# Moving the rounding copy of the third weight chunk from the scalar engine to the vector engine around the layer norm

A Trainium2 kernel in raw Bass, reviewed for correctness before it was run.

## The reference

~~~python
import math
import jax, jax.numpy as jnp
from jax import lax
import numpy as np
D_MODEL = 2048
BATCH = 1
SEQ = 256
DEPTH = 2
N_A_LAYERS = DEPTH // 2
N_B_LAYERS = DEPTH - N_A_LAYERS
RWKV_HEAD = 64
RWKV_HEADS = D_MODEL // RWKV_HEAD
D_DECAY_LORA = max(32, int(round(1.8 * D_MODEL ** 0.5 / 32)) * 32)
D_AAA_LORA = max(32, int(round(1.8 * D_MODEL ** 0.5 / 32)) * 32)
D_GATE_LORA = max(32, int(round(0.6 * D_MODEL ** 0.8 / 32)) * 32)
GN_EPS = 64e-5
MOBA_HEAD_DIM = 128
MOBA_HEADS = D_MODEL // MOBA_HEAD_DIM
MOBA_BLOCK = 256
MOBA_TOPK = 3
MOBA_Q_CHUNK = 32
NEG = -1e30
D_FF = ((8 * D_MODEL // 3 + 255) // 256) * 256
ALPHA = (2 * DEPTH) ** 0.25
BETA = (8 * DEPTH) ** -0.25
LN_EPS = 1e-5
kernel_name = "yoco_rwkv7_moba_deepnorm"
def _layernorm(x, w, b):
    xf = x.astype(jnp.float32)
    mu = jnp.mean(xf, axis=-1, keepdims=True)
    var = jnp.mean(jnp.square(xf - mu), axis=-1, keepdims=True)
    y = (xf - mu) * lax.rsqrt(var + LN_EPS)
    return (y * w + b).astype(x.dtype)
def _swiglu(x, w_gate, w_up, w_down):
    return (jax.nn.silu(x @ w_gate) * (x @ w_up)) @ w_down
def _rwkv7_step(state, inp):
    r_t, w_t, k_t, v_t, a_t, b_t = inp
    sa = jnp.einsum('bhij,bhj->bhi', state, a_t)
    state = (state * w_t[:, :, None, :]
             + sa[..., None] * b_t[:, :, None, :]
             + v_t[..., None] * k_t[:, :, None, :])
    y = jnp.einsum('bhij,bhj->bhi', state, r_t)
    return state, y
def _rwkv7_scan(r, w, k, v, a, b):
    B, S, H, N = r.shape
    seq = tuple(jnp.moveaxis(t.astype(jnp.float32), 1, 0) for t in (r, w, k, v, a, b))
    state0 = jnp.zeros((B, H, N, N), jnp.float32)
    _, y = lax.scan(_rwkv7_step, state0, seq)
    return jnp.moveaxis(y, 0, 1)
def _rwkv7_time_mix(x, mix, w_r, w_k, w_v, w_o, w0, w1, w2, a0, a1, a2,
                    g1, g2, k_k, k_a, r_k, lnx_w, lnx_b):
    B, S, C = x.shape
    H, N = RWKV_HEADS, RWKV_HEAD
    x_prev = jnp.pad(x, ((0, 0), (1, 0), (0, 0)))[:, :-1]
    xx = x_prev - x
    xr = x + xx * mix[0]
    xw = x + xx * mix[1]
    xk = x + xx * mix[2]
    xv = x + xx * mix[3]
    xa = x + xx * mix[4]
    xg = x + xx * mix[5]
    r = xr @ w_r
    k = xk @ w_k
    v = xv @ w_v
    w_log = -jax.nn.softplus(-(w0 + jnp.tanh(xw @ w1) @ w2)) - 0.5
    decay = jnp.exp(-jnp.exp(w_log.astype(jnp.float32)))
    a = jax.nn.sigmoid(a0 + (xa @ a1) @ a2)
    g = jax.nn.sigmoid(xg @ g1) @ g2
    kk = (k * k_k).astype(jnp.float32).reshape(B, S, H, N)
    kk = kk / jnp.maximum(jnp.sqrt(jnp.sum(kk * kk, axis=-1, keepdims=True)), 1e-12)
    k = k * (1.0 + (a - 1.0) * k_a)
    rh = r.reshape(B, S, H, N).astype(jnp.float32)
    kh = k.reshape(B, S, H, N).astype(jnp.float32)
    vh = v.reshape(B, S, H, N).astype(jnp.float32)
    ah = a.reshape(B, S, H, N).astype(jnp.float32)
    y = _rwkv7_scan(rh, decay.reshape(B, S, H, N), kh, vh, -kk, kk * ah)
    mu = jnp.mean(y, axis=-1, keepdims=True)
    var = jnp.mean(jnp.square(y - mu), axis=-1, keepdims=True)
    yn = ((y - mu) * lax.rsqrt(var + GN_EPS)).reshape(B, S, C) * lnx_w + lnx_b
    bonus = (jnp.sum(rh * kh * r_k, axis=-1, keepdims=True) * vh).reshape(B, S, C)
    return ((yn + bonus).astype(x.dtype) * g) @ w_o
def _shared_kv(h, kv_w_k, kv_w_v):
    B, S, C = h.shape
    H, Dh, BLK = MOBA_HEADS, MOBA_HEAD_DIM, MOBA_BLOCK
    n_blocks = -(-S // BLK)
    pad = n_blocks * BLK - S
    k = (h @ kv_w_k).reshape(B, S, H, Dh).transpose(0, 2, 1, 3)
    v = (h @ kv_w_v).reshape(B, S, H, Dh).transpose(0, 2, 1, 3)
    k_pad = jnp.pad(k, ((0, 0), (0, 0), (0, pad), (0, 0)))
    v_pad = jnp.pad(v, ((0, 0), (0, 0), (0, pad), (0, 0)))
    k_mean = jnp.mean(k_pad.reshape(B, H, n_blocks, BLK, Dh).astype(jnp.float32),
                      axis=3).astype(h.dtype)
    return k_pad, v_pad, k_mean
def _moba_attention(x, w_q, w_o, k_pad, v_pad, k_mean):
    B, S, C = x.shape
    H, Dh, BLK, QC = MOBA_HEADS, MOBA_HEAD_DIM, MOBA_BLOCK, MOBA_Q_CHUNK
    n_blocks = k_pad.shape[2] // BLK
    top_k = max(1, min(MOBA_TOPK, n_blocks - 1))
    scale = Dh ** -0.5
    q = (x @ w_q).reshape(B, S, H, Dh).transpose(0, 2, 1, 3)
    k_blocks = k_pad.reshape(B, H, n_blocks, BLK, Dh)
    v_blocks = v_pad.reshape(B, H, n_blocks, BLK, Dh)
    b_ix = jnp.arange(B)[:, None, None, None]
    h_ix = jnp.arange(H)[None, :, None, None]
    def chunk(c):
        t0 = c * QC
        blk = t0 // BLK
        q_c = lax.dynamic_slice_in_dim(q, t0, QC, axis=2)
        gate = jnp.einsum('bhqd,bhnd->bhqn', q_c, k_mean).astype(jnp.float32)
        gate = jnp.where(jnp.arange(n_blocks) < blk, gate, NEG)
        _, sel = lax.top_k(gate, top_k)
        sel_valid = sel < blk
        k_sel = k_blocks[b_ix, h_ix, sel]
        v_sel = v_blocks[b_ix, h_ix, sel]
        s_sel = jnp.einsum('bhqd,bhqnkd->bhqnk', q_c, k_sel).astype(jnp.float32) * scale
        s_sel = jnp.where(sel_valid[..., None], s_sel, NEG).reshape(B, H, QC, top_k * BLK)
        k_own = lax.dynamic_slice_in_dim(k_pad, blk * BLK, BLK, axis=2)
        v_own = lax.dynamic_slice_in_dim(v_pad, blk * BLK, BLK, axis=2)
        s_own = jnp.einsum('bhqd,bhkd->bhqk', q_c, k_own).astype(jnp.float32) * scale
        q_pos = t0 + jnp.arange(QC)
        k_pos = blk * BLK + jnp.arange(BLK)
        s_own = jnp.where(k_pos[None, :] <= q_pos[:, None], s_own, NEG)
        p = jax.nn.softmax(jnp.concatenate([s_sel, s_own], axis=-1), axis=-1).astype(x.dtype)
        p_sel = p[..., :top_k * BLK].reshape(B, H, QC, top_k, BLK)
        p_own = p[..., top_k * BLK:]
        return (jnp.einsum('bhqnk,bhqnkd->bhqd', p_sel, v_sel)
                + jnp.einsum('bhqk,bhkd->bhqd', p_own, v_own))
    out = lax.map(chunk, jnp.arange(S // QC))
    out = out.transpose(1, 0, 3, 2, 4).reshape(B, S, H * Dh)
    return out @ w_o
def setup_inputs(seed: int = 0) -> dict:
    key = jax.random.key(seed)
    ks = iter(jax.random.split(key, 40))
    f32 = jnp.float32
    D, F, H, N = D_MODEL, D_FF, RWKV_HEADS, RWKV_HEAD
    A, Bn = N_A_LAYERS, N_B_LAYERS
    HD = MOBA_HEADS * MOBA_HEAD_DIM
    def dense(shape, fan_in, scale=1.0):
        return jax.random.normal(next(ks), shape, f32) * (scale * fan_in ** -0.5)
    def noise(shape, s):
        return jax.random.normal(next(ks), shape, f32) * s
    ratio = jnp.arange(D, dtype=f32) / (D - 1)
    w0_base = -6.0 + 5.0 * ratio ** 0.85 + 0.5
    return {
        "x": jax.random.normal(next(ks), (BATCH, SEQ, D), f32),
        "a_mix": jax.random.uniform(next(ks), (A, 6, D), f32, 0.1, 0.9),
        "a_w_r": dense((A, D, D), D),
        "a_w_k": dense((A, D, D), D),
        "a_w_v": dense((A, D, D), D),
        "a_w_o": dense((A, D, D), D, BETA),
        "a_w0": w0_base[None, :] + noise((A, D), 0.1),
        "a_w1": dense((A, D, D_DECAY_LORA), D, 0.1),
        "a_w2": dense((A, D_DECAY_LORA, D), D_DECAY_LORA, 0.1),
        "a_a0": noise((A, D), 0.1),
        "a_a1": dense((A, D, D_AAA_LORA), D, 0.1),
        "a_a2": dense((A, D_AAA_LORA, D), D_AAA_LORA, 0.1),
        "a_g1": dense((A, D, D_GATE_LORA), D),
        "a_g2": dense((A, D_GATE_LORA, D), D_GATE_LORA),
        "a_k_k": 0.85 + noise((A, D), 0.02),
        "a_k_a": 1.0 + noise((A, D), 0.02),
        "a_r_k": -0.04 + noise((A, H, N), 0.02),
        "a_lnx_w": 1.0 + noise((A, D), 0.02),
        "a_lnx_b": noise((A, D), 0.02),
        "kv_w_k": dense((D, HD), D),
        "kv_w_v": dense((D, HD), D),
        "b_w_q": dense((Bn, D, HD), D),
        "b_w_o": dense((Bn, HD, D), HD, BETA),
        "ffn_w_gate": dense((DEPTH, D, F), D),
        "ffn_w_up": dense((DEPTH, D, F), D),
        "ffn_w_down": dense((DEPTH, F, D), F, BETA),
        "ln1_w": 1.0 + noise((DEPTH, D), 0.02),
        "ln1_b": noise((DEPTH, D), 0.02),
        "ln2_w": 1.0 + noise((DEPTH, D), 0.02),
        "ln2_b": noise((DEPTH, D), 0.02),
    }
def reference(x, a_mix, a_w_r, a_w_k, a_w_v, a_w_o, a_w0, a_w1, a_w2, a_a0, a_a1, a_a2,
              a_g1, a_g2, a_k_k, a_k_a, a_r_k, a_lnx_w, a_lnx_b, kv_w_k, kv_w_v,
              b_w_q, b_w_o, ffn_w_gate, ffn_w_up, ffn_w_down, ln1_w, ln1_b, ln2_w, ln2_b):
    h = x
    k_pad = v_pad = k_mean = None
    for layer in range(DEPTH):
        if layer < N_A_LAYERS:
            i = layer
            mixed = _rwkv7_time_mix(h, a_mix[i], a_w_r[i], a_w_k[i], a_w_v[i], a_w_o[i],
                                    a_w0[i], a_w1[i], a_w2[i], a_a0[i], a_a1[i], a_a2[i],
                                    a_g1[i], a_g2[i], a_k_k[i], a_k_a[i], a_r_k[i],
                                    a_lnx_w[i], a_lnx_b[i])
        else:
            j = layer - N_A_LAYERS
            mixed = _moba_attention(h, b_w_q[j], b_w_o[j], k_pad, v_pad, k_mean)
        h = _layernorm(ALPHA * h + mixed, ln1_w[layer], ln1_b[layer])
        h = _layernorm(ALPHA * h + _swiglu(h, ffn_w_gate[layer], ffn_w_up[layer], ffn_w_down[layer]),
                       ln2_w[layer], ln2_b[layer])
        if layer == N_A_LAYERS - 1:
            k_pad, v_pad, k_mean = _shared_kv(h, kv_w_k, kv_w_v)
    return h
_drawn_inputs = setup_inputs
def setup_inputs(seed=0):
    import zlib
    import numpy as np
    out = dict(_drawn_inputs(seed))
    spreads = {}
    factors = {'a_w1': 8.0,
     'a_w2': 8.0,
     'a_a0': 5.771,
     'a_a1': 8.0,
     'a_a2': 8.0,
     'a_k_k': 8.0,
     'a_k_a': 8.0,
     'a_r_k': 7.811,
     'a_lnx_w': 8.0,
     'a_lnx_b': 8.0}
    for name, (base, spread) in spreads.items():
        noise = np.random.default_rng([zlib.crc32(name.encode()), seed]).standard_normal(out[name].shape)
        drawn = base * np.exp(spread * noise) if base else spread * noise
        out[name] = __import__('jax').numpy.asarray(drawn.astype(out[name].dtype))
    for name, factor in factors.items():
        out[name] = (out[name] * factor).astype(out[name].dtype)
    return out
~~~

## The kernel before

This version passed the check below.

Parts that the change does not touch are left out, as marked.

~~~python
from contextlib import ExitStack
import numpy as np
import concourse.bass as bass
from concourse import mybir
F32 = mybir.dt.float32
F32R = mybir.dt.float32r
ALU = mybir.AluOpType
ACT = mybir.ActivationFunctionType
AX = mybir.AxisListType
P = 128
D = 2048
T = 256
TT = T // P
KT = D // P
NB = 512
NJ = D // NB
FF = 5632
FT = FF // P
FB = FF // NB
KC = 2
RING = 4
PLAIN = 2
SOLID = 2
FK = 4
FU = FK * 2
CJ = KT // KC
CF = FT // KC
LR = 96
LG = 256
HD = 64
CHUNK = 64
PAIRS = D // P
GROUPS = PAIRS // 2
EARLY = GROUPS // 2
LATE = GROUPS - EARLY
TURNS = [("value", 4), ("value", 5), ("gate", 0), ("gate", 1), ("value", 6), ("value", 7)] + [("gate", g) for g in range(2, GROUPS)]
UNITS = {"value": KT * TT, "gate": 2 * TT}
SOME = {"sums": 2, "state1": 1, "inner3": 1, "outer3": 1, "outer4": 2, "inner5": 3, "outer5": 4}
FILL = (
# ... lines 40 to 48 left out
WHOLE = 4
ZOUT = [(0, ch) for ch in range(WHOLE, 7)] + [(1, ch) for ch in range(7)] + [(0, 7), (1, 7)]
ZMADE = {4: 1, 5: 2, 6: 3, 0: 4, 1: 5, 2: 6, 3: 7, 7: 8}
STEPS = 8
KEPT = 4
OUT = [(0, ch) for ch in range(5)] + [(1, 0), (0, 5)] + [(1, ch) for ch in range(1, 6)] + [(0, 6), (0, 7), (1, 6), (1, 7)]
LEVELS = 6
RING2 = KT // 2
LORA_BANKS = (4, 2, 6)
XPIECES = (0, 2, 4, 6, 8, 12, 16)
NX = len(XPIECES) - 1
PIECES = (0, 2, 4, 8, 12, 16)
NP = len(PIECES) - 1
HEADS = 16
DEPTH = 2
ALPHA = float((2 * DEPTH) ** 0.25)
LN_EPS = 1e-5
GN_EPS = 64e-5
NEG = -1e30
SCALE = float(P) ** -0.5
DECAY = float(np.exp(-0.5))
C_ID, C_TI, C_IND, C_I64, C_LM, C_AR, C_CAP = np.cumsum(
    [0, P, P, 2, CHUNK, LEVELS * CHUNK, 2 * CHUNK]).tolist()
C_END = C_CAP + 3 * P
# ... lines 73 to 94 left out
PH = {}
# ... lines 96 to 102 left out
CHUNKS = _c
LANDED = {PH[n][0] + RING + e: e for n in ("up0", "kvq", "up1") for e in range(PLAIN)}
# ... lines 105 to 119 left out
def trunk(nc, x, rows, rwkv_rows, lora, w, consts, ln_rows, y):
    with ExitStack() as ctx:
        def sem(name):
            return ctx.enter_context(nc.semaphore(name))
        def sb(name, shape, dt=F32, stack=ctx):
            return stack.enter_context(nc.sbuf_tensor(name, shape, dt))
# ... lines 126 to 135 left out
        pad_ring = sb("pad_ring", [P, 176])
        raw = sb("raw", [P, RING, KC, NB])
        with ExitStack() as early:
            rec2 = sb("rec2", [P, 8192], stack=early)
        whi = sb("whi", [P, RING, KC, NB], F32R)
        wlo = sb("wlo", [P, RING, KC, NB], F32R)
        with ExitStack() as early:
# ... lines 143 to 156 left out
        ps = ctx.enter_context(nc.psum_tensor("ps", [P, 8, NB], F32))
# ... lines 158 to 164 left out
        KB = 256
        K_ = carve(big, 0, TT, D)
        L_ = carve(big, 16 * KB, TT, D)
# ... lines 168 to 171 left out
        R_ = carve(big, 40 * KB, TT, D)
        KN_ = carve(big, 56 * KB, TT, D)
        A_ = carve(big, 72 * KB, TT, D)
        xT = carve(big, 88 * KB, KT, T + 1)
        V_ = carve(big, 88 * KB, TT, D)
        xxT = carve(big, 104 * KB + KB // 2, KT, T)
        LK = big[:, 16 * KB:96 * KB].rearrange("p (n x) -> p n x", n=2)
# ... lines 179 to 201 left out
        G = [tmp(place, 8 * 4 * CHUNK).rearrange("p (l x t n h c) -> p l x t n h c", l=2, x=2, t=TT, n=2, h=2) for place in ("rec2", "a2t")]
        RI = [tmp(place, 2, 4, 3, CHUNK) for place in ("rec2", "a2t")]
        XT = [tmp(place, 2, 4 * CHUNK) for place in ("rec2", "a2t")]
        X, Z, XS = tmp("rec2", 2, 4 * CHUNK), tmp("rec2", 2, 4 * CHUNK), tmp("rec2", 4 * CHUNK)
        BK = tmp("rec2", 2, 2, TT, P)
        UHW = tmp("a2t", 2, 4, 2, CHUNK)
        MQ = tmp("a2t", 2, 3, P)
        S = tmp("a2t", 2, 3, CHUNK)
        PC = carve(pad_ring, 0, 3, 2, 4)
# ... lines 211 to 213 left out
        E = carve(big, 36 * KB, 2, TT, 2 * P)
        BH = (A_, K_)
        rk = carve(big, 32 * KB, NB)
        ntmp = carve(big, 36 * KB, TT, NB)
        zf = carve(big, 104 * KB + KB // 2, WHOLE * KC, T)
        rawf = raw[:].rearrange("p s k n -> p s (k n)").rearrange("p s (k n) -> p s k n", k=FK)
        H = carve(common, 0, TT, D)
        Zn = carve(common, 16 * KB, TT, D)
# ... lines 222 to 224 left out
        wb_last = carve(a2t, 0, 2, D)
        land = carve(big, 88 * KB, PLAIN, KC, NB)
        spare = alo.rearrange("p (s k m) t -> p s k (m t)", s=RING, k=KC)
        done = carve(held, 0, TT, D)
# ... lines 229 to 235 left out
        QKT = [carve(big, (100 + 4 * n) * KB, 2, 4 * P) for n in range(2)]
        Sm = [carve(big, (108 + 3 * n) * KB, 2, 3 * P) for n in range(2)]
        PT = [carve(big, (114 + 3 * n) * KB, 2, 3 * P) for n in range(2)]
        cap = carve(big, 120 * KB, 3 * P)
        raw_landed = [sem(f"raw_landed{s}") for s in range(RING)]
        hi_done, split_done, chunk_used = sem("hi_done"), sem("split_done"), sem("chunk_used")
        bank_free = [sem("bank_free0"), sem("bank_free1")]
        x_in = [sem(f"x_in{b}") for b in range(NX)]
# ... lines 244 to 283 left out
        def _(sp):
            def chunk(c, s, src):
                if not isinstance(c, int) or c >= RING:
                    sp.wait_ge(split_done, c - (RING - 1))
                sp.dma_start(raw[:, s], src.rearrange("(k p) n -> p k n", p=P)).then_inc(raw_landed[s], 16)
            def stream(c0, mats, kt, col):
                for n, m in enumerate(mats):
# ... lines 291 to 293 left out
            def stream_first(c0, m, done):
                for ch in range(CJ):
                    rows = m[ch * KC * P:(ch + 1) * KC * P, 0:NB]
                    if c0 + ch in LANDED:
                        s = ch % RING
                        sp.wait_ge(raw_landed[s], (c0 // RING + 1) * 16)
                        sp.wait_ge(chunk_used, done)
                        sp.dma_start(land[:, ch - RING], rows.rearrange("(k p) n -> p k n", p=P)).then_inc(raw_landed[s], 16)
                    else:
                        chunk(c0 + ch, ch % RING, rows)
            def stream_next(c0, m, cs):
                for ch in range(CJ):
                    rows = m[ch * KC * P:(ch + 1) * KC * P, cs]
                    if ch < PLAIN:
                        sp.wait_ge(chunk_used, c0 - CJ + ch + 1)
                        sp.wait_ge(raw_landed[ch], ((c0 + ch) // RING) * 16)
                        sp.dma_start(raw[:, ch], rows.rearrange("(k p) n -> p k n", p=P)).then_inc(raw_landed[ch], 16)
                    else:
                        chunk(c0 + ch, ch % RING, rows)
# ... lines 313 to 354 left out
            for g in range(WHOLE):
                sp.wait_ge(fill_used, LATE * KT // FK - RING + g + 1)
                sp.dma_start(raw[:, g], w["o"][g * KC * P:(g + 1) * KC * P, 0:NB].rearrange("(k p) n -> p k n", p=P)).then_inc(fill_landed[g], 16)
            for e, (b, ch) in enumerate(ZOUT):
                if e < RING:
# ... lines 360 to 508 left out
        def _(pe):
            mm, tr = nc.tensor.matmul, nc.tensor.transpose
            def chunk(c, ch, parity, kt, hi, lo):
                s = (ch + (CF * parity if kt == FT else 0)) % RING
                pe.wait_ge(split_done, c + (ch + 1))
                for k2 in range(KC):
                    k = ch * KC + k2
                    for t in range(TT):
                        o, tok = ps[:, 2 * parity + t, :], slice(t * P, (t + 1) * P)
                        mm(o, hi[:, k, tok], whi[:, s, k2, :], start=(k == 0), stop=False)
                        mm(o, hi[:, k, tok], wlo[:, s, k2, :], start=False, stop=False)
                        last = mm(o, lo[:, k, tok], whi[:, s, k2, :], start=False, stop=(k == kt - 1))
                last.then_inc(chunk_used, 1)
            def job(c, u, parity, kt, hi, lo):
# ... lines 523 to 525 left out
            def last_job(c, u, kt, hi, lo):
# ... lines 527 to 531 left out
                for t in range(TT):
                    tok = slice(t * P, (t + 1) * P)
                    for ch in range(per - kept, per):
                        s = (ch + (CF if kt == FT else 0)) % RING
                        wh, wl = (held_hi[ch - per + kept], held_lo[ch - per + kept]) if ch < per - RING else (whi[:, s], wlo[:, s])
                        if t == 0:
                            pe.wait_ge(split_done, c + ch + 1)
# ... lines 539 to 805 left out
            def out_parts(n):
                for _ in range(n):
                    g, k2, t = part[0] // 4, part[0] // 2 % 2, part[0] % 2
                    if part[0] % 4 == 0:
                        pe.wait_ge(fill_landed[g], 16 * (LATE * KT // FK // RING + 1))
                        pe.wait_ge(zt_kept, g + 1)
                    last = mm(ps[:, t, :], zf[:, KC * g + k2, t * P:(t + 1) * P], raw[:, g, k2, :], start=(g == 0 and k2 == 0), stop=False)
                    if part[0] % 4 == 3:
                        last.then_inc(w_used, 1)
# ... lines 815 to 920 left out
            def z_chunk(e):
# ... lines 922 to 926 left out
                for k2 in range(KC):
                    k = ch * KC + k2
                    for t in range(TT):
                        o, tok, s = ps[:, 2 * b + t, :], slice(t * P, (t + 1) * P), e % RING
                        mm(o, ahi[:, k, tok], whi[:, s, k2, :], start=(b == 1 and k == 0), stop=False)
                        mm(o, ahi[:, k, tok], wlo[:, s, k2, :], start=False, stop=False)
                        last = mm(o, alo[:, k, tok], whi[:, s, k2, :], start=False, stop=(k == KT - 1))
                last.then_inc(chunk_used, 1)
            for e in range(len(ZOUT)):
# ... lines 936 to 939 left out
            def normed_job(n, name):
# ... lines 941 to 949 left out
                def plain(t, ch):
                    tok = slice(t * P, (t + 1) * P)
                    pe.wait_ge(ln_aff, (n * TT + t) * CJ + ch + 1)
                    pe.wait_ge(raw_landed[ch], (c // RING + 1) * 16)
                    for k2 in range(KC):
                        k = ch * KC + k2
                        last = mm(ps[:, t, :], hF[:, k, tok], raw[:, ch, k2, :], start=(k == 0), stop=False)
                    if t:
                        last.then_inc(chunk_used, 1)
                for b in range(NJ):
                    turned(0, b)
                pe.wait_ge(bank_free[0], j // 2 + 1)
                for ch in range(PLAIN):
                    plain(0, ch)
                for b in range(NJ):
                    turned(1, b)
                for ch in range(PLAIN):
                    plain(1, ch)
                for ch in range(PLAIN, CJ):
                    pe.wait_ge(ln_hi, n * CJ + ch - PLAIN + 1)
                    chunk(c, ch, 0, KT, ahi, alo)
                pe.wait_ge(ln_hi, (n + 1) * CJ)
# ... lines 972 to 1041 left out
            def out_chunk(e):
# ... lines 1043 to 1047 left out
                for k2 in range(KC):
                    k = ch * KC + k2
                    for t in range(TT):
                        o, tok, s = ps[:, 2 * b + t, :], slice(t * P, (t + 1) * P), e % RING
                        mm(o, ahi[:, k, tok], whi[:, s, k2, :], start=(k == 0), stop=False)
                        mm(o, ahi[:, k, tok], wlo[:, s, k2, :], start=False, stop=False)
                        last = mm(o, alo[:, k, tok], whi[:, s, k2, :], start=False, stop=(k == KT - 1))
                last.then_inc(chunk_used, 1)
            def linear(p, n):
# ... lines 1057 to 1091 left out
        def _(act):
            A = nc.scalar.activation
            def split_hi(c, u, n):
                for ch in range(n):
                    s = (c + ch if isinstance(c, int) else ch) % RING
                    act.wait_ge(raw_landed[s], ((c + ch) // RING + 1 if isinstance(c, int) else u + ch // RING + 1) * 16)
                    src = raw[:, s]
                    if isinstance(c, int) and c + ch in LANDED:
                        src = land[:, LANDED[c + ch]]
                        act.wait_ge(chunk_used, c + ch - LANDED[c + ch] - RING)
                    elif not isinstance(c, int) or c + ch >= RING:
                        act.wait_ge(chunk_used, c + (ch - RING + 1))
                    nc.scalar.copy(whi[:, s], src).then_inc(hi_done, 1)
            nc.scalar.dma_start(ident[:], consts[:, C_ID:C_ID + P]).then_inc(id_in, 16)
            nc.scalar.dma_start(rowsn[0:6 * KT], rows).then_inc(rows_in, 16)
# ... lines 1107 to 1252 left out
                if s:
                    solutions(s - 1, 1)
                if s == 7:
                    outer(s, 1, lambda: (keep_gate(3), solutions(s - 1, 0)))
                else:
                    outer(s, 1, (lambda: solutions(s - 1, 0)) if s else None)
                if s and more:
                    own_decays(s + 1)
                outer(s, 2)
                if s == 7:
                    keep_gate(4)
                    keep_gate(5)
                if s in (0, 5):
                    keep({0: 4, 5: 6}[s])
                outer(s, 3)
                if s:
                    outputs(s - 1)
                if s == 7:
                    keep_gate(6)
                if more:
                    turned(s + 1, 0)
                outer(s, 4)
                if s == 7:
                    for g, bank in ((0, 4), (1, 6), (2, 5)):
                        keep_zt(g, bank)
                if s == 2:
                    keep(5)
                if more:
                    turned(s + 1, 1)
                if s == 6:
                    keep(7)
                if s == 2:
                    keep_gate(0)
                outer(s, 5)
                if more:
                    first(s + 1)
                if s in (2, 6):
                    keep_gate({2: 1, 6: 2}[s])
                if more:
                    for a in (1, 0):
                        value_part(s + 1, a)
                if s:
                    squares(s - 1)
                if s + 2 < GROUPS:
                    decays(s + 2)
            keep_zt(3, 4)
            for a in (1, 0):
                solutions(GROUPS - 1, a)
            keep_gate(GROUPS - 1)
            outputs(GROUPS - 1)
            c = PH["wo"][0]
            def z_hi(g, src):
                k = slice(g * KC, (g + 1) * KC)
                if g >= WHOLE:
                    act.wait_ge(z_tr, g + 1)
                nc.scalar.copy(ahi[:, k], src).then_inc(zhi_done, 1)
            def z_bank(bank):
                return ps[:, bank, :].rearrange("p (k t) -> p k t", k=KC)
            z_hi(4, z_bank(2))
            z_hi(5, z_bank(3))
            split_hi(c, 0, 1)
            split_hi(c + 1, 0, 1)
            squares(GROUPS - 1)
            z_hi(6, z_bank(6))
            split_hi(c + 2, 0, 1)
            for g in range(WHOLE):
                z_hi(g, zf[:, KC * g:KC * (g + 1)])
            split_hi(c + 3, 0, 10)
            z_hi(7, z_bank(5))
            split_hi(c + 13, 0, len(ZOUT) + (NJ - 2) * CJ - 13)
            def quiet_jobs(c0, n, kt):
                per = kt // KC
                with act.Fori(0, n // 2 - 1) as i:
                    split_hi(i * (2 * per) + (c0 + RING), i * (2 * per // RING) + (c0 + RING) // RING, 2 * per)
                c = c0 + (n - 2) * per + RING
                split_hi(c, c // RING, 2 * per - RING)
            def norm_affine(n, c0):
                def affine(t):
                    for b in range(NJ):
                        act.wait_ge(ln_tr, (n * TT + t) * NJ + b + 1)
                        for k2 in range(4):
                            k = 4 * b + k2
                            ins = A(hF[:, k, t * P:(t + 1) * P], ps[:, 4 + b, k2 * P:(k2 + 1) * P], ACT.Identity,
                                    scale=lnT[:, (n * 2) * KT + k:(n * 2) * KT + k + 1],
                                    bias=lnT[:, (n * 2 + 1) * KT + k:(n * 2 + 1) * KT + k + 1])
                            if t == 0 and k % KC == 0 and k < PLAIN * KC:
                                ins.then_inc(hi_done, 1)
                            if k % KC == KC - 1:
                                ins.then_inc(ln_aff, 1)
                affine(0)
                act.wait_ge(raw_landed[PLAIN], (c0 // RING + 1) * 16)
                act.wait_ge(chunk_used, c0 + PLAIN - RING + 1)
                nc.scalar.copy(whi[:, PLAIN], raw[:, PLAIN]).then_inc(hi_done, 1)
                affine(1)
            def held_out():
                act.wait_ge(bank_free[0], (PH["down1"][1] + NJ - 2) // 2 + 2)
                for ch in range(CHUNKS - 2 * RING, CHUNKS):
                    s, late = ch % RING, ch >= CHUNKS - RING
                    act.wait_ge(raw_landed[s], (ch // RING + 1) * 16)
                    if late:
                        act.wait_ge(chunk_used, ch - 2 * RING + 1)
                    nc.scalar.copy(whi[:, s] if late else held_hi[ch - CHUNKS + 2 * RING], raw[:, s]).then_inc(hi_done, 1)
            def ffn(layer):
                c0, _ = PH[f"up{layer}"]
                u0 = layer * FB
                def hidden_hi(i, f0):
                    act.wait_ge(h_tr, i + 1)
                    A(hThi[:, f0, :], ps[:, 4:6, :].rearrange("p a (k t) -> p (a k) t", k=2), ACT.Copy).then_inc(hhi_done, 1)
                split_hi(c0 + RING, c0 // RING + 1, CJ)
                act.wait_ge(chunk_used, c0 + CJ)
                A(gtmp, ps[:, 0:2, :], ACT.Silu).then_inc(bank_free[0], 1)
                split_hi(c0 + RING + CJ, c0 // RING + 1 + CJ // RING, CJ)
                act.wait_ge(h_done, (1 if layer == 0 else 3) * TT)
                with act.Fori(0, FB - 1) as i:
                    c = i * (2 * CJ) + (c0 + 2 * CJ)
                    u = i * (2 * CJ // RING) + (c0 + 2 * CJ) // RING
                    split_hi(c + RING, u + 1, CJ)
                    act.wait_ge(h_tr, i + (u0 + 1))
                    act.wait_ge(chunk_used, c + CJ)
                    A(gtmp, ps[:, 0:2, :], ACT.Silu).then_inc(bank_free[0], 1)
                    hidden_hi(i + u0, bass.ds(i * 4, 4))
                    split_hi(c + (RING + CJ), u + (1 + CJ // RING), CJ)
                c = PH[f"down{layer}"][0] + RING
                split_hi(c, c // RING, 1)
                hidden_hi(u0 + FB - 1, slice((FB - 1) * 4, FB * 4))
                split_hi(c + 1, c // RING, NJ * CF - RING - 1 - layer * 2 * RING)
            norm_affine(0, PH["up0"][0])
            ffn(0)
            norm_affine(1, PH["kvq"][0])
            c = PH["kvq"][0]
            split_hi(c + RING, c // RING + 1, CJ + 6)
            act.wait_ge(h_done, 2 * TT)
            for b in range(2):
                if b == 1:
                    split_hi(c + RING + CJ + 6, 0, 2)
                act.wait_ge(chunk_used, c + (b + 1) * CJ)
                nc.scalar.copy(Kn[:, :, b * NB:(b + 1) * NB], ps[:, 2 * b:2 * b + 2, :]).then_inc(bank_free[b], 1)
            project(c + 2 * CJ, 2, Kn, 2 * NB)
            project(c + NJ * CJ, NJ, Vn)
            q0 = c + 2 * NJ * CJ
            def keep_q(b):
                act.wait_ge(chunk_used, q0 + (b + 1) * CJ)
                nc.scalar.copy(Qn[:, :, b * NB:(b + 1) * NB], ps[:, 2 * (b % 2):2 * (b % 2) + 2, :]).then_inc(bank_free[b % 2], 1)
            def probs(i):
                sm, mx = Sm[i % 2], asm[i % 2]
                act.wait_ge(nm_set, i + 1)
                for h in range(2):
                    A(sm[:, h, 0:P], sm[:, h, 0:P], ACT.Exp, bias=mx[:, 0, 0, h:h + 1], scale=SCALE, accum_out=mx[:, 1, 0, h:h + 1])
                    last = A(sm[:, h, P:3 * P], sm[:, h, P:3 * P], ACT.Exp, bias=mx[:, 0, 1, h:h + 1], scale=SCALE, accum_out=mx[:, 1, 1, h:h + 1])
                last.then_inc(p_set, 1)
            def keep_pt(i):
                act.wait_ge(pt_made, i + 1)
                nc.scalar.copy(PT[i % 2], ps[:, 4:6, 0:3 * P]).then_inc(pt_set, 1)
            def keep_out(i):
                act.wait_ge(o_made, i + 1)
                if i < KEPT:
                    nc.scalar.copy(okept[:, i], ps[:, 6:8, 0:T]).then_inc(o_kept, 1)
                    return
                act.wait_ge(chunk_used, min(PH["ao"][0], PH["ao"][0] - CJ + i + 1))
                nc.scalar.copy(ahi[:, 2 * i:2 * i + 2], ps[:, 6:8, 0:T]).then_inc(ohi_set, 1)
            def hand_over(i):
                act.wait_ge(chunk_used, PH["ao"][0] - CJ + i + 1)
                nc.scalar.copy(ahi[:, 2 * i:2 * i + 2], okept[:, i]).then_inc(ohi_set, 1)
            A(nsmall[:, 0:1], rstd[:, 0:1], ACT.Exp)
            split_hi(q0 + RING, 0, CJ)
            keep_q(0)
            for p in range(STEPS):
                ahead = q0 + CJ + 4 * p + RING
                split_hi(ahead, 0, 1)
                if p == 5:
                    hand_over(0)
                split_hi(ahead + 1, 0, 1)
                if p:
                    keep_pt(p - 1)
                if p == 5:
                    hand_over(1)
                split_hi(ahead + 2, 0, 1)
                if p == 5:
                    hand_over(2)
                if p == 1 or p == 3 or p == 5:
                    keep_q(p // 2 + 1)
                probs(p)
                split_hi(ahead + 3, 0, 1)
# ... lines 1436 to 1449 left out
        def _(dve):
            V = nc.vector
# ... lines 1452 to 1467 left out
            def split_lo(c, n, s0=0):
                for ch in range(n):
                    s = (s0 + ch) % RING
                    dve.wait_ge(hi_done, c + (ch + 1))
                    src = land[:, LANDED[c + ch]] if isinstance(c, int) and c + ch in LANDED else raw[:, s]
                    V.tensor_tensor(wlo[:, s], src, whi[:, s].bitcast(F32), ALU.subtract).then_inc(split_done, 1)
            V.memset(warm, 0.0).then_inc(warm_set, 1)
            then(V.memset(xT[:, :, 0:1], 0.0))
# ... lines 1476 to 1716 left out
                then(V.tensor_tensor(yv, yv, bcast_row(parw[:, g % 2]), ALU.mult))
                then(V.tensor_tensor(yv, yv, vv, ALU.add))
                V.tensor_tensor(yv, yv, gv, ALU.mult).then_inc(last_z, 1)
            dve.wait_ge(bonus_set, GROUPS)
            z_lo(4, z_bank(2))
            z_lo(5, z_bank(3))
            split_lo(c, 1)
            group_norm(GROUPS - 1, 0)
            group_norm(GROUPS - 1, 1)
            split_lo(c + 1, 1, 1)
            z_lo(6, z_bank(6))
            split_lo(c + 2, 1, 2)
            for g in range(WHOLE):
                z_lo(g, zf[:, KC * g:KC * (g + 1)])
            for n in range(2, 6):
                split_lo(c + n + 1, 1, (n + 1) % RING)
                group_norm(GROUPS - 1, n)
            dve.wait_ge(y_normed, GROUPS)
            split_lo(c + 7, 1, 7 % RING)
            finish(GROUPS - 1)
            split_lo(c + 8, 5)
            z_lo(7, z_bank(5))
            def residual(c0, kt, n):
                per = kt // KC
                done = [c0 + (b + 1) * per for b in range(NJ)]
                if n in (0, 2):
                    order = (ZOUT, OUT)[n // 2]
                    done = [c0 + 1 + max(e for e, (b, _) in enumerate(order) if b == 0)] + [c0 + len(order) + m * per for m in range(3)]
                at = c0 + RING + {0: 9, 1: 1, 2: 2 * CJ - RING, 3: 1}[n]
                ends = [n + RING for n in done[:3]] + done[3:]
                if n in (0, 2):
                    ends[0] -= 1
                for b in range(NJ):
                    for ch in range(at, ends[b]):
                        s = ch % RING
                        e = ch - CHUNKS + 2 * RING
                        wh, wl = (held_hi[e], held_lo[e]) if 0 <= e < RING else (whi[:, s], wlo[:, s])
                        dve.wait_ge(hi_done, ch + 1)
                        V.tensor_tensor(wl, raw[:, s], wh.bitcast(F32), ALU.subtract).then_inc(split_done, 1)
                    at = ends[b]
                    if b == NJ - 1:
                        break
                    dve.wait_ge(chunk_used, done[b])
                    if b == 0 and n == 0:
                        dve.wait_ge(h0_in, 16)
                    cs = slice(b * NB, (b + 1) * NB)
                    V.scalar_tensor_tensor(out=Zn[:, :, cs], in0=H[:, :, cs], scalar=ALPHA, in1=ps[:, 2 * (b % 2):2 * (b % 2) + 2, :],
                                           op0=ALU.mult, op1=ALU.add).then_inc(bank_free[b % 2], 1)
                    dve.wait_ge(bank_free[b % 2], (c_jobs[n] + b) // 2 + 2)
                    for t in range(TT):
                        V.bn_stats(stats[:, t, b, :], Zn[:, t, cs])
            def last_block(c0, kt, n, t):
                c_next = c0 + NJ * kt // KC - (WHOLE if n == 0 else 0)
                cs = slice((NJ - 1) * NB, NJ * NB)
                if t == 0:
                    dve.wait_ge(tile_done, n + 1)
                else:
                    dve.wait_ge(chunk_used, c_next)
                ins = V.scalar_tensor_tensor(out=Zn[:, t, cs], in0=H[:, t, cs], scalar=ALPHA, in1=ps[:, 2 + t, :], op0=ALU.mult, op1=ALU.add)
                if t == 0 and c_next == CHUNKS:
                    then(ins)
                elif t == 0:
                    ins.then_inc(split_done, 1)
                    dve.wait_ge(split_done, c_next + 1)
                else:
                    ins.then_inc(bank_free[1], 1)
                    dve.wait_ge(bank_free[1], (c_jobs[n] + NJ - 1) // 2 + 2)
                ins = V.bn_stats(stats[:, t, NJ - 1, :], Zn[:, t, cs])
                if c_next < CHUNKS and t:
                    ins.then_inc(split_done, 1)
                    dve.wait_ge(split_done, c_next + PLAIN)
                else:
                    then(ins)
                then(V.bn_aggr(mv[:, t, :], stats[:, t]))
                V.tensor_scalar(var[:, t:t + 1], mv[:, t, 1:2], LN_EPS, None, ALU.add).then_inc(var_set, 1)
            def centred(n, t, b):
                if b == 0:
                    dve.wait_ge(root_set, n * TT + t + 1)
                cs = slice(b * NB, (b + 1) * NB)
                V.tensor_scalar(Zn[:, t, cs], Zn[:, t, cs], mv[:, t, 0:1], rstd[:, t:t + 1], ALU.subtract, ALU.mult).then_inc(xhat_done, 1)
            def split_act(n, g):
                dve.wait_ge(ln_aff, (n * TT + 1) * CJ + g + 1)
                k = slice(g * KC, (g + 1) * KC)
                then(V.tensor_copy(ahi[:, k], hF[:, k]))
                V.tensor_tensor(alo[:, k], hF[:, k], ahi[:, k].bitcast(F32), ALU.subtract).then_inc(ln_hi, 1)
            def norm(n, c_prev, kt, c0):
                for t in range(TT):
                    last_block(c_prev, kt, n, t)
                    for b in range(NJ):
                        centred(n, t, b)
                split_lo(c0 + PLAIN, 1, PLAIN)
                dve.wait_ge(raw_landed[RING - 1], (c0 // RING + 1) * 16)
                dve.wait_ge(chunk_used, c0)
                V.tensor_copy(whi[:, RING - 1], raw[:, RING - 1]).then_inc(hi_done, 1)
                split_act(n, PLAIN)
                split_lo(c0 + RING - 1, 1, RING - 1)
                split_act(n, RING - 1)
                for g in range(RING, CJ):
                    split_act(n, g)
                    split_lo(c0 + g, 1, g % RING)
                dve.wait_ge(chunk_used, c0 + PLAIN)
                for g in range(PLAIN):
                    split_act(n, g)
            c_jobs = [PH["wo"][1], PH["down0"][1], PH["ao"][1], PH["down1"][1]]
            def natural(n, t, j):
                if j == 0:
                    dve.wait_ge(wb_in, (n + 1) * 16)
                    then(V.tensor_tensor(H[:, t], Zn[:, t], wb[:, 0], ALU.mult))
                else:
                    V.tensor_tensor(H[:, t], H[:, t], wb[:, 1], ALU.add).then_inc(h_done, 1)
            def natural_and_split(n, c0):
                c = c0 + CJ
                for t in range(TT):
                    for j in range(2):
                        split_lo(c, 2, c % RING)
                        natural(n, t, j)
                        c += 2
                split_lo(c, c0 + RING + 2 * CJ - c, c % RING)
            def ffn(layer):
                c0, j0 = PH[f"up{layer}"]
                u0 = layer * FB
                def multiply(c_end, up_seen):
                    dve.wait_ge(bank_free[0], up_seen)
                    dve.wait_ge(chunk_used, c_end)
                    V.tensor_tensor(gtmp, gtmp, ps[:, 2:4, :], ALU.mult).then_inc(bank_free[1], 1)
                def hidden_lo(i, f0):
                    dve.wait_ge(hhi_done, i + 1)
                    V.tensor_tensor(hTlo[:, f0, :], ps[:, 4:6, :].rearrange("p a (k t) -> p (a k) t", k=2),
                                    hThi[:, f0, :].bitcast(F32), ALU.subtract).then_inc(hlo_done, 1)
                natural_and_split(2 * layer, c0)
                with dve.Fori(0, FB - 1) as i:
                    c = i * (2 * CJ) + (c0 + 2 * CJ)
                    multiply(c, i + (j0 // 2 + 2))
                    split_lo(c + RING, CJ)
                    hidden_lo(i + u0, bass.ds(i * 4, 4))
                    split_lo(c + (RING + CJ), CJ)
                multiply(c0 + FB * 2 * CJ, j0 // 2 + FB + 1)
                split_lo(PH[f"down{layer}"][0] + RING, 1)
                hidden_lo(u0 + FB - 1, slice((FB - 1) * 4, FB * 4))
            residual(PH["wo"][0], KT, 0)
            norm(0, PH["wo"][0], KT, PH["up0"][0])
            ffn(0)
            residual(PH["down0"][0], FT, 1)
            norm(1, PH["down0"][0], FT, PH["kvq"][0])
            natural_and_split(1, PH["kvq"][0])
            quiet(PH["kvq"][0] + 2 * CJ, 6)
            q0 = PH["kvq"][0] + 2 * NJ * CJ
            def ahead(at):
                split_lo(q0 + at + RING, 1, at % RING)
            def keep_qkt(i):
                dve.wait_ge(qk_tr, i + 1)
                if i >= 2:
                    dve.wait_ge(s_made, i - 1)
                V.tensor_copy(QKT[i % 2], ps[:, 4:6, :]).then_inc(qkt_set, 1)
            def maxima(i):
                sm, mx = Sm[i % 2], asm[i % 2][:, 0]
                dve.wait_ge(s_made, i + 1)
                if i >= 2:
                    dve.wait_ge(pt_made, i - 1)
                V.tensor_tensor(sm, ps[:, 6:8, 0:3 * P], cap.unsqueeze(1).broadcast_to([P, 2, 3 * P]), ALU.min).then_inc(s_read, 1)
                dve.wait_ge(s_read, i + 1)
                V.tensor_reduce(mx[:, 0], sm[:, :, 0:P], AX.X, ALU.max)
                then(V.tensor_reduce(mx[:, 1], sm[:, :, P:3 * P], AX.X, ALU.max))
                V.tensor_scalar(mx, mx, NEG / SCALE, -SCALE, ALU.max, ALU.mult).then_inc(nm_set, 1)
            def norm_probs(i):
                sm, rs = Sm[i % 2], asm[i % 2][:, 2]
                dve.wait_ge(p_set, i + 1)
                then(V.reciprocal(rs, asm[i % 2][:, 1]))
                V.tensor_tensor(sm[:, :, 0:P], sm[:, :, 0:P], rs[:, 0].unsqueeze(2).broadcast_to([P, 2, P]), ALU.mult)
                V.tensor_tensor(sm[:, :, P:3 * P], sm[:, :, P:3 * P], rs[:, 1].unsqueeze(2).broadcast_to([P, 2, 2 * P]),
                                ALU.mult).then_inc(p_normed, 1)
            def out_lo(i):
                dve.wait_ge(ohi_set, i + 1)
                V.tensor_tensor(alo[:, 2 * i:2 * i + 2], okept[:, i] if i < KEPT else ps[:, 6:8, 0:T],
                                ahi[:, 2 * i:2 * i + 2].bitcast(F32), ALU.subtract).then_inc(olo_set, 1)
            split_lo(q0 + RING, CJ)
            dve.wait_ge(cap_in, 16)
            for p in range(STEPS):
                at = CJ + 4 * p
                keep_qkt(p)
                ahead(at)
                if p == 5:
                    out_lo(0)
                ahead(at + 1)
# ... lines 1901 to 1933 left out
_OUT = ((1, T, D), "float32")
def kernel(**inputs):
# ... lines 1936 to 1939 left out
    def give(name, a):
        a = np.ascontiguousarray(a)
        arrays[name] = a
        return nc.dram_tensor(name, a.shape, mybir.dt.from_np(a.dtype), kind="ExternalInput").ap()
# ... lines 1944 to 1954 left out
    y = nc.dram_tensor("y", _OUT[0], F32, kind="ExternalOutput").ap()
# ... lines 1956 to 1958 left out
~~~

## The change

At each layer norm that feeds a new matmul phase, chunks 0 and 1 of the first weight block are used unsplit, and chunks 2 and 3 are split into a high and a low part. Previously the scalar engine rounded chunk 2 between its two affine passes, and the vector engine rounded chunk 3. The vector engine now rounds both in one loop, once it has centred both token tiles. The scalar engine can then go straight from `affine(0)` to `affine(1)`, which shortens the path to the transposed activations.

~~~diff
--- before.py
+++ after.py
@@ -1339,11 +1339,8 @@
                                 ins.then_inc(hi_done, 1)
                             if k % KC == KC - 1:
                                 ins.then_inc(ln_aff, 1)
                 affine(0)
-                act.wait_ge(raw_landed[PLAIN], (c0 // RING + 1) * 16)
-                act.wait_ge(chunk_used, c0 + PLAIN - RING + 1)
-                nc.scalar.copy(whi[:, PLAIN], raw[:, PLAIN]).then_inc(hi_done, 1)
                 affine(1)
             def held_out():
                 act.wait_ge(bank_free[0], (PH["down1"][1] + NJ - 2) // 2 + 2)
                 for ch in range(CHUNKS - 2 * RING, CHUNKS):
@@ -1803,12 +1800,13 @@
                 for t in range(TT):
                     last_block(c_prev, kt, n, t)
                     for b in range(NJ):
                         centred(n, t, b)
+                for ch in range(PLAIN, RING):
+                    dve.wait_ge(raw_landed[ch], (c0 // RING + 1) * 16)
+                    dve.wait_ge(chunk_used, c0 + ch - RING + 1)
+                    V.tensor_copy(whi[:, ch], raw[:, ch]).then_inc(hi_done, 1)
                 split_lo(c0 + PLAIN, 1, PLAIN)
-                dve.wait_ge(raw_landed[RING - 1], (c0 // RING + 1) * 16)
-                dve.wait_ge(chunk_used, c0)
-                V.tensor_copy(whi[:, RING - 1], raw[:, RING - 1]).then_inc(hi_done, 1)
                 split_act(n, PLAIN)
                 split_lo(c0 + RING - 1, 1, RING - 1)
                 split_act(n, RING - 1)
                 for g in range(RING, CJ):
~~~

## The check

The check is the build for the chip, then a run in the instruction-level simulator with its race detector on. The run must end, and the outputs must be finite and agree with the reference within bounds. The ways it can end:

A. it passes
B. a data race: two accesses to the same memory (SBUF, PSUM or DRAM) that nothing orders, a PSUM bank conflict among them
C. a semaphore race: a wait that different increments can meet, or an increment or clear that is not ordered with a wait and can change what the wait sees
D. deadlock or hang: instructions wait on each other for ever, whether the build finds the cycle, the simulator stops, or the run times out
E. NaN or inf turns up in an output or on the way
F. wrong values: finite, but they differ from the reference by more than the check allows
G. a read of memory that was never written or still holds another tile's data, or an access out of bounds
H. the build refuses the kernel: no space, an operand or instruction that the hardware rules do not allow, or a check of the builder such as low-precision accumulation
I. the chip stops the program with an error

## The review, before the run

**Semaphore `hi_done`: least trust.** Write c0 for the phase's first chunk, with PLAIN = 2 and RING = 4. `residual` has already waited for every chunk before c0, so the vector engine enters the tail of `norm` knowing `hi_done` ≥ c0.

Old order:
- The scalar engine gave increments 1 and 2 from `affine(0)` (k = 0 and k = 2) and increment 3 from the `whi[:, PLAIN]` copy.
- The vector engine passed `split_lo(c0 + PLAIN, 1, PLAIN)`, which waits for c0+3, and only then issued its own copy, increment 4.
- The first four increments therefore formed one ordered chain, although two engines made them.

New order:
- The scalar engine gives A1 and A2 in `affine(0)`, runs `affine(1)`, then gives A5 and A6 from `split_hi(c0 + RING, ...)`.
- The vector engine issues D3 and D4 from the new loop, then immediately waits for c0+3.

The next question is whether anything orders A1 and A2 before D3. Before D3 the vector engine waits for:
- `tile_done`, and `chunk_used` ≥ c0 in `last_block`. The tensor engine finishes that job before it transposes for `affine(0)`.
- `root_set` in `centred`. No visible scalar code between the affine passes produces it.
- `raw_landed[ch]` and `chunk_used` ≥ c0-1 and c0 in the loop. These concern weight DMAs and the previous job.

None of these depends on `affine(0)`. A1 and A2 are therefore concurrent with D3 and D4, and the wait for c0+3 can be met by {A1, A2, D3} or {A1, D3, D4}.

A third set is possible. The `LANDED` branch lets A5 and A6 go once `chunk_used` reaches c0 and the `land` DMA has arrived. The scalar engine no longer depends on chunk 2, so {A1, A2, A5} also reaches c0+3 while D3 is still in flight.

Program order does not close this gap. The Trainium skill (VectorE: DVE Perf Modes) says that a same-engine read after write needs a semaphore. The kernel agrees, with `then(...)` between dependent vector operations. There is no `then` between D3 and the subtract that reads `whi[:, 2]`. The shared count is the only fence, and it does not name D3. Likely timing still gives the right data, since A1 and A2 come early and A5 follows sixteen activations. A detector that reasons about ordering should object anyway.

**The c0+4 wait.** `split_act(n, PLAIN)` comes first. Its `ln_aff` wait covers A1 and A2, and its `then` follows D3 and D4 in the vector queue. This wait is sound.

**Totals.** Two affine increments plus two vector copies make four, as before. Later waits from c0+5 keep their numbers.

**`whi[:, 2]` reuse.** The loop waits for `chunk_used` ≥ c0-1, and `last_block(t=1)` has already seen c0. The old readers are finished.

**`raw[:, 2]`.** The wait for `(c0 // RING + 1) * 16` is unchanged. SP refills the slot through `chunk(c0 + 6, ...)`, which waits for `split_done` ≥ c0+3, after the subtract.

**Tensor engine reads.** `chunk` waits for `split_done` c+ch+1, which comes from the subtract after the copy.

**Deadlock.** D3 and D4 need only old chunks and landed DMAs. `affine(1)` needs transposes of tiles that were centred before the loop. No cycle appears.

**PSUM.** The banks and the order of accesses to them do not change.

**Types and numerics.** `V.tensor_copy` from F32 to F32R was already used for slot 3. The low part is computed from the stored high part, so the sum is preserved.

**Other phases.** The visible norms before `up0` and `kvq` share these helpers, so both sides change together and the counts still match.

Chances: A 0.19, B 0.07, C 0.69, D 0.02, E 0.00, F 0.02, G 0.01, H 0.00, I 0.00.

Forecast: C.

## The result

The version failed with a semaphore race.

~~~text
SemaphoreRace: DVE (I-15916) waits for semaphore $104 hi_done >= 111, which can be met by Activation (I-13007) (incremented it to 109), Activation (I-13009) (incremented it to 110), DVE (I-15911) (incremented it to 111) and also by Activation (I-13007) (incremented it to 109), DVE (I-15911) (incremented it to 111), DVE (I-15914) (incremented it to 112): on hardware the wait may pass after either.
~~~

## The repair

A later version passed the same check. Against the failing version:

~~~diff
--- before.py
+++ after.py
@@ -1329,19 +1329,19 @@
             def norm_affine(n, c0):
                 def affine(t):
                     for b in range(NJ):
                         act.wait_ge(ln_tr, (n * TT + t) * NJ + b + 1)
                         for k2 in range(4):
                             k = 4 * b + k2
                             ins = A(hF[:, k, t * P:(t + 1) * P], ps[:, 4 + b, k2 * P:(k2 + 1) * P], ACT.Identity,
                                     scale=lnT[:, (n * 2) * KT + k:(n * 2) * KT + k + 1],
                                     bias=lnT[:, (n * 2 + 1) * KT + k:(n * 2 + 1) * KT + k + 1])
-                            if t == 0 and k % KC == 0 and k < PLAIN * KC:
+                            if t == 0 and k % KC == 0 and k < RING * KC:
                                 ins.then_inc(hi_done, 1)
                             if k % KC == KC - 1:
                                 ins.then_inc(ln_aff, 1)
                 affine(0)
                 affine(1)
             def held_out():
                 act.wait_ge(bank_free[0], (PH["down1"][1] + NJ - 2) // 2 + 2)
                 for ch in range(CHUNKS - 2 * RING, CHUNKS):
                     s, late = ch % RING, ch >= CHUNKS - RING
@@ -1798,19 +1798,19 @@
                 V.tensor_tensor(alo[:, k], hF[:, k], ahi[:, k].bitcast(F32), ALU.subtract).then_inc(ln_hi, 1)
             def norm(n, c_prev, kt, c0):
                 for t in range(TT):
                     last_block(c_prev, kt, n, t)
                     for b in range(NJ):
                         centred(n, t, b)
                 for ch in range(PLAIN, RING):
                     dve.wait_ge(raw_landed[ch], (c0 // RING + 1) * 16)
                     dve.wait_ge(chunk_used, c0 + ch - RING + 1)
-                    V.tensor_copy(whi[:, ch], raw[:, ch]).then_inc(hi_done, 1)
+                    then(V.tensor_copy(whi[:, ch], raw[:, ch]))
                 split_lo(c0 + PLAIN, 1, PLAIN)
                 split_act(n, PLAIN)
                 split_lo(c0 + RING - 1, 1, RING - 1)
                 split_act(n, RING - 1)
                 for g in range(RING, CJ):
                     split_act(n, g)
                     split_lo(c0 + g, 1, g % RING)
                 dve.wait_ge(chunk_used, c0 + PLAIN)
                 for g in range(PLAIN):
~~~

## Which parts matter

Each of these was run through the same check:

- only the part of the repair at lines 1338 to 1338 (from `if t == 0 and k % KC == 0 and k < PLAIN * KC:`) of the failing version: failed with a semaphore race, as before
- only the part of the repair at lines 1807 to 1807 (from `V.tensor_copy(whi[:, ch], raw[:, ch]).then_inc(hi_done, 1)`) of the failing version: deadlocked ("DeadlockException: Deadlock detected! / simulate(): machine quiescent with 43 timeline(s) still parked — deadlock: /   core 0 I-13221: parked on SemWait { wait: SyncWait { sync_type: semaphore, id: 229, ant_name: Some("h_tr"), wait_mode: sem_ge_imm, wait_value: Some(11), wait_reg: None }, receive_overhead_ns: 8 }")

## Why

**The fault.** The new loop in `norm` lets the vector engine increment `hi_done` before the scalar engine's increments for the same phase are known to be there:

`V.tensor_copy(whi[:, ch], raw[:, ch]).then_inc(hi_done, 1)`

In the same phase `affine(0)` gives two increments through `if t == 0 and k % KC == 0 and k < PLAIN * KC:`, at k = 0 and k = 2. Call these A1 and A2, and the vector copies of slots 2 and 3 D3 and D4. Next on the vector engine is `split_lo(c0 + PLAIN, 1, PLAIN)`, which waits for `hi_done` ≥ c0+3.

The message fits with c0 = 108, so c0+3 = 111. A1 went to 109, A2 to 110, D3 to 111 and D4 to 112. The tool's two ways are {A1, A2, D3} and {A1, D3, D4}. The second leaves A2 out, so nothing orders A2 before the wait. The run itself reached the values in the good order; the objection is to the order that nothing forbids. By the visible helpers, 111 is too small for the norm before `kvq`, so this is the norm before `up0`.

**Why the earlier version passed.** A1, A2 and the scalar copy of slot 2 were three increments of one engine. The vector engine waited for c0+3 before its own copy gave the fourth, so these four increments formed one chain.

**The repair.** It has two lines, and the runs of parts show that both are needed.

- Line 1807 becomes `then(V.tensor_copy(whi[:, ch], raw[:, ch]))`. The vector copies no longer touch `hi_done`; the fence that the kernel uses between dependent vector operations now orders them before the subtract. The definition of `then` is left out, so its effect is read from its use.
- Line 1338 becomes `k < RING * KC`. KC is 2 and RING is 4, so k = 0, 2, 4, 6 give four increments from one engine. The phase keeps its total of four.

With both, c0+3 can be met only by the first three scalar increments. This cures the fault: the count has one source in this phase, and the copies have a fence of their own.

**Line 1338 alone** leaves D3 and D4 on the semaphore, and the race remains. It would also give six increments in place of four.

**Line 1807 alone** gives two too few. Write d for the first chunk of `down0`, which is c0+176.

- The scalar engine gives 2 in `affine(0)`, then one for each chunk from c0+4 to d+3, and one for d+4 in `split_hi(c, c // RING, 1)`. That is 179, so `hi_done` stands at d+3.
- The next scalar line is `hidden_hi(u0 + FB - 1, ...)`, which waits for `h_tr` ≥ 11 (u0 = 0, FB = 11). This matches the parked wait.
- The vector loop's last `split_lo` ends with chunk d+3, which needs `hi_done` ≥ d+4. In code order this stands before `multiply(c0 + FB * 2 * CJ, ...)`, which makes the last hidden block.

So the scalar engine waits for transposes of a block the vector engine has not multiplied, while the vector engine waits for the scalar engine's next increment. The lines that produce `h_tr` are left out, and only one parked instruction is printed; that link is inferred.

**Not settled.** The message names two ways to meet the wait. Whether the increment for chunk c0+4 could also meet it was not shown.

## On a chip

For the subtract on slot 2, harm is not shown: both ways the tool names include D3, the copy whose data that subtract reads. If a later scalar increment stood in for D3, D4 would still run between the copy and the subtract, and the Trainium skill (VectorE: DVE Perf Modes) reports that one intervening vector operation removed the stale read. On that evidence mainly the checker objects, but no chip run is shown.

## The review in hindsight

The review was right, and what decided it was listing what the vector engine has waited for before D3 and finding that "None of these depends on `affine(0)`." From that it wrote out "{A1, A2, D3} or {A1, D3, D4}", exactly the two ways in the message.

Its account of the consequences is weaker. It says "Program order does not close this gap" and notes that no `then` stands between D3 and the subtract. It does not weigh that D4 stands there, or that both of its first two sets already contain D3. Only its third set, {A1, A2, A5}, leaves D3 out, and the tool did not report that one. "Likely timing still gives the right data" therefore rests on timing, where, for the two sets the tool reported, their contents give a firmer reason.

## What to carry to other kernels

When a piece of work that increments a shared counting semaphore moves to another engine, equal totals are not enough: list which increments can meet each wait, and check that the engines' increments are still chained. A wait that used to stand between two engines' increments may have been the whole chain. If the work now runs on the engine that consumes it, one remedy is a local fence, with one engine supplying the whole count; check first that no other engine takes that count as proof that the work is done. Change both sides together, since here either half alone left the race or ran two short and hung much later.
